# A change to a kernel

A Trainium2 kernel in Tile. Each change is traced through the code before it is run; then its result is given, and at the end why.

## The inputs

From the reference program:

~~~python
D_MODEL = 1024
BATCH = 1
SEQ = 1024
DEPTH = 2
PLE_DIM = 256
ROPE_THETA = 500000.0
MAX_POS_OFFSET = 4096
A_HEAD_DIM = 64
A_HEADS = D_MODEL // (2 * A_HEAD_DIM)
A_ROT = A_HEAD_DIM // 4
A_PATTERNS = ((128, 1), (512, 4), (2048, 16))
B_HEADS = D_MODEL // 128
B_Q_LORA = 3 * D_MODEL // 8
B_KV_LORA = D_MODEL // 4
B_NOPE = 64
B_ROPE = 32
B_V = 64
C_HEAD_DIM = 64
C_HEADS = D_MODEL // (2 * C_HEAD_DIM)
C_ROT = C_HEAD_DIM // 4
D_FF = 256 * math.ceil(8 * D_MODEL / 3 / 256)
CONV_WIDTH = 3
Q_BLOCK = 128
LN_EPS = 1e-5
RMS_EPS = 1e-6
NEG_INF = -1e30
N_AB = (DEPTH + 1) // 2
N_C = DEPTH // 2
ALPHA = (2 * DEPTH) ** 0.25
BETA = (8 * DEPTH) ** -0.25
A_WIDTH = A_HEADS * A_HEAD_DIM
AB_IN = 3 * A_WIDTH + B_Q_LORA + B_KV_LORA + B_ROPE
AB_MIX = A_WIDTH + B_HEADS * B_V
C_QK = C_HEADS * 2 * C_HEAD_DIM
C_MIX = C_HEADS * 2 * C_HEAD_DIM
kernel_name = "hybrid_dilated_mla_diff_encoder"
~~~

The reference program's inputs, by name, type and shape:

~~~text
x: float32 [1, 1024, 1024]
p: float32 [2, 1, 1024, 256]
positions: int32 [1, 1024]
ab_w_in: float32 [1, 1024, 2208]
ab_q_norm: float32 [1, 384]
ab_w_q_up: float32 [1, 384, 768]
ab_kv_norm: float32 [1, 256]
ab_w_kv_up: float32 [1, 256, 1024]
ab_w_out: float32 [1, 1024, 1024]
c_w_qkv: float32 [1, 1024, 3072]
c_lambda: float32 [1, 4, 64]
c_subln: float32 [1, 128]
c_w_out: float32 [1, 1024, 1024]
ln_mix_g: float32 [2, 1024]
ln_mix_b: float32 [2, 1024]
ffn_w_gate: float32 [2, 1024, 2816]
ffn_w_up: float32 [2, 1024, 2816]
ffn_conv_w: float32 [2, 3, 2816]
ffn_conv_b: float32 [2, 2816]
ffn_w_down: float32 [2, 2816, 1024]
ln_ffn_g: float32 [2, 1024]
ln_ffn_b: float32 [2, 1024]
ple_w_gate: float32 [2, 1024, 1024]
ple_w_proj: float32 [2, 256, 1024]
~~~

## The kernel

This version passes the check below. Parts that the changes do not touch are left out, as marked.

~~~python
import math
from contextlib import ExitStack
import concourse.bass as bass
import concourse.tile as tile
from concourse import bass_utils, mybir
from concourse._compat import with_exitstack
F32 = mybir.dt.float32
F32R = mybir.dt.float32r
I32 = mybir.dt.int32
AF = mybir.ActivationFunctionType
ALU = mybir.AluOpType
AX = mybir.AxisListType
P = 128
NT = 8
NK = 8
NF = 22
# ... lines 17 to 22 left out
PE_SLOTS = ((15, 5, 0), (6, 1, 0))
# ... lines 24 to 26 left out
def tile_hybrid_encoder(
    ctx: ExitStack,
    tc: tile.TileContext,
    x_in: bass.AP,
# ... lines 31 to 51 left out
    w_gate: bass.AP,
    w_up: bass.AP,
# ... lines 54 to 56 left out
    w_pp: bass.AP,
    out: bass.AP,
):
    nc = tc.nc
    cp = ctx.enter_context(tc.tile_pool(name="cp", bufs=1))
    sm = ctx.enter_context(tc.tile_pool(name="sm", bufs=6))
    up = ctx.enter_context(tc.tile_pool(name="up", bufs=N_UNITS))
    ps = ctx.enter_context(tc.tile_pool(name="ps", bufs=2, space=bass.MemoryType.PSUM))
    dr = ctx.enter_context(tc.tile_pool(name="dr", bufs=1, space=bass.MemoryType.DRAM))
    count = [0]
    def nm(s):
        count[0] += 1
        return f"{s}_{count[0]}"
    def unit(s, shape, dt=F32):
        return up.tile(shape, dt, tag="u", name=nm(s))
    def runit(s, shape):
# ... lines 73 to 84 stand in the diff
    def new_region(kb):
        if region[0] is not None:
            region[0].close()
        region[0] = Region(kb)
    def rtile(s, shape, dt=F32R):
        return region[0].tile(s, shape, dt)
    def small(s, shape, dt=F32, bufs=6):
        return sm.tile(shape, dt, tag=s, name=nm(s), bufs=bufs)
    def mid1(s, shape, dt=F32, tag="nat"):
        return sm.tile(shape, dt, tag=tag, name=nm(s), bufs=3 if tag == "nat" else 2)
    def mid2(s, shape, dt=F32):
        return sm.tile(shape, dt, tag="mid2", name=nm(s), bufs=4)
    def big(s, shape, dt=F32):
        return sm.tile(shape, dt, tag="big", name=nm(s), bufs=1)
    def bank(s):
        return ps.tile([P, 512], F32, tag="b", name=nm(s), bufs=4)
    def banks2(s):
        return ps.tile([P, 1024], F32, tag="s", name=nm(s), bufs=2)
# ... lines 103 to 110 left out
    def lo_part(lo, src, hi):
        nc.vector.tensor_tensor(lo, src, f32(hi), op=ALU.subtract)
    def split(raw, h, l, hi=None, lo=None):
        if hi is nc.scalar:
            nc.scalar.copy(h, raw)
        else:
            pool_copy(h, raw)
        (lo or nc.vector).tensor_tensor(l, raw, f32(h), op=ALU.subtract)
    def load_split(dram, shape, s, make=runit, hi=None, lo=None):
        r = region[0].raw(s + "r", shape)
        nc.sync.dma_start(out=r, in_=dram)
        h, l = make(s + "h", shape), make(s + "l", shape)
        split(r, h, l, hi, lo)
# ... lines 124 to 142 left out
    def rope_tables():
# ... lines 144 to 157 left out
        c2 = 1.9350051879882812e-3
        c3 = two_pi - c1 - c2
        res = []
        for quarter, shift in ((0.0, 0.0), (0.25, math.pi / 2)):
            k = mid2("k", shp)
# ... lines 163 to 165 left out
            nc.vector.tensor_scalar(k, k, big_c, None, op0=ALU.subtract)
            for j, c in enumerate((c1, c2, c3)):
# ... lines 168 to 172 left out
            res.append(r)
# ... lines 174 to 181 left out
    def rope(src, dst, c2, s2, n, half):
        shp = [P, n, 2 * half]
        t1 = small("rope1", shp, bufs=2)
        t2 = small("rope2", shp, bufs=2)
        cb = c2.unsqueeze(1).to_broadcast(shp)
        sb = s2.unsqueeze(1).to_broadcast(shp)
        eng = nc.gpsimd
        eng.tensor_tensor(t1, src, cb, op=ALU.mult)
# ... lines 190 to 196 left out
    convt = cp.tile([P, 2, NF, 4], F32, name="convt")
# ... lines 198 to 201 left out
    def constants():
# ... lines 203 to 212 left out
        nc.vector.tensor_tensor(neglam, lam2[:, 1:2], lam2[:, 0:1], op=ALU.subtract)
        nc.vector.tensor_scalar(neglam, neglam, LAM_INIT, None, op0=ALU.subtract)
    mix = [dr.tile([NK, P, 1024], F32, name=f"mix{i}") for i in range(2)]
    pes = [dr.tile([NT, P, 1024], F32, name=f"pes{i}") for i in range(2)]
    xres = dr.tile([NT, P, 1024], F32, name="xres")
    xmid = [dr.tile([NT, P, 1024], F32, name=f"xmid{i}") for i in range(2)]
    gated = [dr.tile([NF, P, 1024], F32, name=f"gated{i}") for i in range(2)]
    def transposed(xn, put):
        for b in range(2):
            pt = blocks(bank("xt"))
            for j in range(4):
                k = 4 * b + j
                transpose(pt[:, j, :], xn[:, k * P:(k + 1) * P])
            put(b, pt)
    class XTok:
        def __init__(self):
            self.h, self.l, self.raw = [None] * NT, [None] * NT, {}
        def put(self, t, xn):
            self.h[t] = runit("xth", [P, NK, P])
            self.l[t] = runit("xtl", [P, NK, P])
            def put(b, pt):
                h, l = self.h[t][:, 4 * b:4 * b + 4, :], self.l[t][:, 4 * b:4 * b + 4, :]
                nc.scalar.copy(h, pt)
                lo_part(l, pt, h)
            transposed(xn, put)
        def begin(self, t, blk):
            raw = unit("x0r", [P, NK, P])
            self.h[t], self.l[t] = runit("xth", [P, NK, P]), runit("xtl", [P, NK, P])
            blk.w = []
            for i in range(4):
                ks = slice(2 * i, 2 * i + 2)
                nc.sync.dma_start(out=raw[:, ks], in_=xT_in[t, :, ks])
                blk.load_part(i, True)
                nc.scalar.copy(self.h[t][:, ks], raw[:, ks])
                lo_part(self.l[t][:, ks], raw[:, ks], self.h[t][:, ks])
        def load(self, t):
            self.raw[t] = unit("x0r", [P, NK, P])
            nc.sync.dma_start(out=self.raw[t], in_=xT_in[t])
        def split(self, t):
            self.h[t], self.l[t] = runit("xth", [P, NK, P]), runit("xtl", [P, NK, P])
            raw = self.raw.pop(t)
            nc.scalar.copy(self.h[t], raw)
            lo_part(self.l[t], raw, self.h[t])
        def tok(self, k, t):
            return self.h[t][:, k, :], self.l[t][:, k, :]
    def add(o, a, b, op=ALU.add, eng=None):
        (eng or nc.vector).tensor_tensor(f32(o), f32(a), f32(b), op=op)
    def split_value(v, h, l, hi=None):
        if hi is nc.gpsimd:
            pool_copy(h, v)
        else:
            nc.scalar.copy(h, v)
        lo_part(l, v, h)
    class XSeven:
        def __init__(self):
            self.h, self.l, self.t2 = {}, {}, None
        def make(self, name, n=2):
            for x in (self.h, self.l):
                x.setdefault(name, []).extend(runit("x" + name, [P, 2, 512]) for _ in range(n))
        def put(self, t, xn):
            if t == 0:
                self.make("b00")
                self.make("b10")
            if t == 4:
                self.make("t1")
                self.make("b11")
                self.t2 = [unit("t2", [P, 2, 512]) for _ in range(2)]
            if t >= 4:
                t1 = mid2("t1", [P, 4, P])
            def put(b, pt):
                for j in range(2):
                    src, at = pt[:, 2 * j:2 * j + 2, :], (slice(None), slice(None), tk(t))
                    if t < 4 or b == 1:
                        name = ("b00" if b == 0 else "b10") if t < 4 else "b11"
                        h, l = self.h[name][j][at], self.l[name][j][at]
                        nc.scalar.copy(h, src)
                        lo_part(l, src, h)
                    v = t1[:, 2 * j:2 * j + 2, :] if t >= 4 else None
                    if t >= 4 and b == 0:
                        add(v, src, self.h["b00"][j][at], ALU.subtract)
                        add(v, v, self.l["b00"][j][at], ALU.subtract)
                        split_value(v, self.h["t1"][j][at], self.l["t1"][j][at])
# ... lines 295 to 315 stand in the diff
        def __init__(self):
            self.h = [runit("pth", [P, 4, 256]) for _ in range(2)]
            self.l = [runit("ptl", [P, 4, 256]) for _ in range(2)]
        def put(self, t, pr):
            sl = slice((t % 2) * P, (t % 2) * P + P)
            def put(b, pt):
                nc.scalar.copy(self.h[b][:, :, sl], pt)
                lo_part(self.l[b][:, :, sl], pt, self.h[b][:, :, sl])
            transposed(pr, put)
        def terms(self):
            return [(k, self.h[k // 4][:, k % 4, :], self.l[k // 4][:, k % 4, :]) for k in range(NK)]
    class PTA:
        def __init__(self, t):
            self.hf, self.base = t // 4, (t % 4) // 2
            self.h = [runit("pth", [P, 4, 256]), runit("pth", [P, 3, 256])]
# ... lines 331 to 334 left out
        def put(self, t, e):
            sl = slice((t % 2) * P, (t % 2) * P + P)
            lo, n = other_tiles(t)
            for x, first, blk, m in ((0, 0, 0, 4), (1, 4, lo - self.base, n)):
                pt = blocks(bank("xt"))
                for j in range(m):
                    transpose(pt[:, j, :], e[:, (first + j) * P:(first + j + 1) * P])
                h, l = self.h[x][:, blk:blk + m, sl], self.l[x][:, blk:blk + m, sl]
                nc.scalar.copy(h, pt[:, 0:m, :])
                lo_part(l, pt[:, 0:m, :], h)
# ... lines 345 to 347 left out
    def other_tiles(t):
        lo, hi = max(t % 4 - 1, 0), min(t % 4 + 1, 3)
        return lo, hi - lo + 1
    def exp_rows(dst, s, negmax, l):
        nc.scalar.activation(dst, s, AF.Exp, bias=negmax, scale=1.0, accum_out=l)
    def av_pair(vat, odd, pt, oT, q4):
        po = bank("av")[:, 0:256]
        terms = pt.terms()
        for n, (k, h, l) in enumerate(terms):
            nc.tensor.matmul(po, lhsT=vat(k), rhs=h, start=n == 0, stop=False)
            nc.tensor.matmul(po, lhsT=vat(k), rhs=l, start=False, stop=n == len(terms) - 1)
        m, c = (slice(64, 128), slice(0, 64)) if odd else (slice(0, 64), slice(64, 128))
        tmp = mid1("avt", [P, 256], tag="avt")
        nc.scalar.copy(tmp[m, :], po[c, :])
        nc.vector.tensor_tensor(oT[m, q4 * 256:q4 * 256 + 256], po[m, :], tmp[m, :], op=ALU.add)
    class Plan:
        def __init__(self):
            self.at = {}
        def add(self, slot, place, *steps):
            self.at.setdefault((slot, place), []).extend(steps)
        def spread(self, steps, first, last):
            n = last - first + 1
            for j, step in enumerate(steps):
                self.add(first + j * n // len(steps), "mid", step)
        def run(self, slot, place):
            for step in self.at.get((slot, place), ()):
                step()
    def pipeline(items, plan):
        n = len(items)
        items[0].prep()
        items[1].prep()
        items[2].prep()
        plan.run(-1, "first")
        items[0].a()
        plan.run(-1, "last")
        pending = None
        for i in range(n):
            plan.run(i, "first")
            if i + 1 < n:
                items[i + 1].a()
            if i + 3 < n:
                items[i + 3].prep()
            plan.run(i, "mid")
            if pending is not None:
                pending.c()
                pending = None
            items[i].b()
            if items[i].t % 2 == 1:
                pending = items[i]
            plan.run(i, "last")
        pending.c()
    class Block64:
        def __init__(self, xt, wdram, is_a):
            self.xt, self.wdram, self.is_a = xt, wdram, is_a
# ... lines 402 to 404 left out
        def load(self, idle=False):
            self.w = []
            for i in range(4):
                self.load_part(i, idle or self.is_a)
        def load_part(self, i, idle):
            if idle:
                hi, lo = nc.gpsimd if i % 2 else nc.scalar, nc.vector
            else:
                hi, lo = nc.gpsimd, nc.gpsimd if i else nc.vector
# ... lines 414 to 420 left out
        def project(self, t, lag=1):
# ... lines 422 to 428 left out
            for k in range(NK):
                xh, xl = self.xt.tok(k, t)
                wh, wl = self.w[k // 2]
# ... lines 432 to 475 left out
    class ItemA:
# ... lines 477 to 509 left out
        def c(self):
            if self.j == 0 and self.t == 1:
                self.st["oT"] = unit("oT", [P, 1024])
            oT = self.st["oT"]
# ... lines 514 to 517 left out
    class BlockB:
# ... lines 519 to 523 left out
        def steps(self):
            out = []
            if self.pr % 2 == 0:
                out += [self.g.load] + [lambda t=t: self.g.project(t) for t in range(NT)]
            out.append(self.load)
            out += [lambda t=t: self.project(t) for t in range(NT)]
            return out
        def load(self):
            self.w = self.cT.gain_split(w_kvup[self.pr], [P, 2, 256], 3, "wk")
# ... lines 533 to 562 left out
    class GroupB:
# ... lines 564 to 566 left out
        def load(self):
            self.w = (self.cT.gain_split(w_qup[self.g, :, 0:2, :], [P, 2, 384], 0, "wq")
                      + self.cT.gain_split(w_qup[self.g, :, 2:3, :], [P, 1, 384], 2, "wq"))
# ... lines 570 to 608 left out
    class Latent:
# ... lines 610 to 629 left out
        def load(self, n, dram):
            self.w = [load_split(dram[:, 2 * i:2 * i + 2, :], [P, 2, n], "wb", rtile, nc.gpsimd if i % 2 else nc.scalar) for i in range(4)]
        def steps(self):
            out = [lambda t=t: self.project(t, 384) for t in range(NT)]
            out += [lambda: self.load(288, w_ckv)]
            out += [lambda t=t: self.project(t, 288) for t in range(NT)]
            out += [self.turn]
            return out
        def project(self, t, n):
# ... lines 639 to 645 left out
            for k in range(NK):
                xh, xl = self.xt.tok(k, t)
                wh, wl = self.w[k // 2]
# ... lines 649 to 673 left out
    class ItemC:
# ... lines 675 to 696 left out
        def c(self):
            oT = self.st["oT"]
# ... lines 699 to 758 left out
    def last_plan(plan, i, first, end):
        w, wp, pp = [], [], []
        def load():
            new_region(4)
            for k in range(2):
                wp.append(load_split(w_pp[i, k], [P, 1024], "wp", rtile))
                pp.append(load_split(pT_in[i, :, k, :], [P, 1024], "pp", rtile if k == 0 else runit))
# ... lines 766 to 776 left out
        mid, late, hold = PE_SLOTS[i]
        plan.add(first - 1, "mid", load)
        for t in range(NT):
            for n in range(2):
                j = 2 * t + n
                slot = end if j >= 16 - hold else first + j * mid // (16 - hold)
                plan.add(slot, "mid", lambda t=t, n=n: project(t, n))
        for k in range(NK):
            plan.add(first + late + k * (end - first - late) // NK, "mid", lambda k=k: weight(k))
        mt = MixTiles(i)
        plan.add(end - MT_SLOT[i], "mid", lambda: mt.seven(0))
        return w, mt
    def mixer_ab(xt):
        mask = big("mask", [P, 1664])
        st = {}
        last = {}
        def sink(i):
            def f(oT):
                if i < 7:
                    nc.sync.dma_start(out=mix[0][i], in_=oT)
                last["oT"] = oT
            return f
        ablk = [Block64(xt, w_a[i], True) for i in range(4)]
        new_region(3)
        xt.begin(0, ablk[0])
        for t in range(1, 4):
            xt.load(t)
        xt.split(1)
        rope_tables()
        for t in range(NT):
            if t + 4 < NT:
                xt.load(t + 4)
# ... lines 809 to 812 left out
            if t + 2 < NT:
                xt.split(t + 2)
            ablk[0].project(t, 2)
        ablk[0].keys(NT - 2)
        cT = Latent(xt)
        grp = [GroupB(cT, g) for g in range(2)]
        bblk = [BlockB(cT, grp[i // 2], i) for i in range(4)]
        items, plan = [], Plan()
        for i in range(4):
            sti = {"sink": sink(i)}
            items += [ItemA(ablk[i], j, t, mask, sti) for j in range(2) for t in range(NT)]
            if i < 3:
                ablk[i + 1].plan(plan, 16 * i - 1, 2)
            else:
                plan.add(16 * i - 1, "mid", lambda: cT.load(384, w_cq))
                plan.spread(cT.steps() + bblk[0].steps(), 16 * i, 16 * i + 13)
                plan.add(16 * i + 14, "mid", lambda: bblk[0].keys(NT - 1))
        for i in range(4):
            sti = {"sink": sink(4 + i)}
            items += [ItemB(bblk[i], j, t, sti) for j in range(2) for t in range(NT)]
            if i < 3:
                plan.spread(bblk[i + 1].steps(), 64 + 16 * i, 64 + 16 * i + 13)
                plan.add(64 + 16 * i + 14, "mid", lambda i=i: bblk[i + 1].keys(NT - 1))
            else:
                w, mt = last_plan(plan, 0, 112, 127)
        plan.add(-1, "first", lambda: ablk[0].keys(NT - 1))
        plan.add(-1, "last", lambda: ablk[1].load(True), lambda: ablk[1].project(0))
        pipeline(items, plan)
        return w, mt, last["oT"]
    def mixer_c(xt, late):
        new_region(3)
        oT2 = big("oT2", [P, 2, 1024])
        last = {}
        def sink(i):
            def f(oT):
                if i < 7:
                    nc.sync.dma_start(out=mix[1][i], in_=oT)
                last["oT"] = oT
            return f
        blk = [Block64(xt, w_c[i], False) for i in range(8)]
        blk[0].load(True)
        for t in range(NT):
            blk[0].project(t, 2)
            if t == 1:
                late()
        blk[0].keys(NT - 2)
        items, plan = [], Plan()
        for i in range(8):
            sti = {"sink": sink(i), "oT": oT2[:, i % 2, :] if i < 7 else unit("oT", [P, 1024])}
            items += [ItemC(blk[i], t, sti) for t in range(NT)]
            if i < 7:
                blk[i + 1].plan(plan, 8 * i - 1, 1)
            else:
                w, mt = last_plan(plan, 1, 56, 63)
        plan.add(-1, "first", lambda: blk[0].keys(NT - 1))
# ... lines 868 to 874 stand in the diff
            if t < NT:
                if t not in m:
                    mt.seven(t)
                mt.last(t, oT)
# ... lines 879 to 939 stand in the diff
                self.o["a00"], self.two = s[:, 0:512], s[:, 512:1024]
            else:
                self.o[name] = self.two if name == "s2" else bank("pb")
            wh, wl = self.w.h[name], self.w.l[name]
            for k in range(4):
                xh, xl = self.xt.tok(self.X[name], k)
                mm3(self.o[name], wh[:, k, :], wl[:, k, :], xh, xl, k == 0, k == 3)
        def read(self):
            def plus(o, a, name):
                nc.vector.tensor_tensor(o, a, self.o[name], op=ALU.add)
# ... lines 950 to 956 stand in the diff
                if name == "m":
                    self.m = mid2("m", [P, 512])
                    nc.scalar.copy(self.m, self.o["a00"])
                elif name == "u2":
                    u = unit("u", [P, 2, 512])
                    self.u2, self.u3 = u[:, 0, :], u[:, 1, :]
# ... lines 963 to 975 stand in the diff
                elif name == "c01":
                    plus(self.u2, self.u2, "s4")
                    self.c01 = self.u2
                had.discard(name)
# ... lines 980 to 991 stand in the diff
                nc.vector.scalar_tensor_tensor(c[:, to:to + n], src, cw[:, j:j + 1], c[:, to:to + n],
# ... lines 993 to 1002 stand in the diff
                if name == "c10":
                    gate(f + nh, 1, pr.c10, pr.c11)
                if name == "c01":
                    gate(f, 0, pr.c00, pr.c01)
            else:
                if name == ("c00" if f else "c01"):
                    times(0, 0, pr.c00)
                if name == "c10":
                    times(1, 0, pr.c10)
                    times(1, 1, pr.c11)
                    spill(1, f + nh)
                if name == "c01":
                    times(0, 1, pr.c01)
                    spill(0, f)
        def finished(n):
            if n >= 0:
# ... lines 1019 to 1073 stand in the diff
        def load(n):
            f = fs[n]
            out = []
            for dram, hi in ((w_down[i, f], nc.gpsimd), (gated[i][f], nc.scalar)):
                v = unit("dr", [P, 1024]) if n < 2 * GRP else region[0].raw("dr", [P, 1024])
                nc.sync.dma_start(out=v, in_=dram)
                h, l = runit("dh", [P, 1024]), runit("dl", [P, 1024])
# ... lines 1081 to 1086 stand in the diff
                    before(t)
                for n in range(2):
                    sl = slice(512 * n, 512 * n + 512)
                    po = bank("pd")
                    for a, (wh, wl, gh, gl) in enumerate(group):
                        mm3(po, gh[:, t * P:(t + 1) * P], gl[:, t * P:(t + 1) * P], wh[:, sl], wl[:, sl],
                            a == 0, a == len(group) - 1)
                    if first:
                        nc.vector.scalar_tensor_tensor(xns[t][:, sl], xns[t][:, sl], ALPHA, po,
# ... lines 1096 to 1108 stand in the diff
            for a in range(n + 2 * GRP, n + 3 * GRP):
                if a < NF:
                    load(a)
            if n + GRP >= NF:
                before = prefetch()
            down([ready.pop(a) for a in range(n, n + GRP)], n == 0, before)
    class Embedding:
        def __init__(self, i, xns, sink):
            self.i, self.xns, self.sink = i, xns, sink
            self.w, self.st, self.rows = [], {}, {}
        def load(self):
            for k in range(NK):
                self.w.append(load_split(w_ple[self.i, k], [P, 1024], "wg", rtile if k < 3 else runit, nc.scalar,
                                         nc.gpsimd if k % 2 else nc.vector))
            self.ln = LN(ln_fg[self.i], ln_fb[self.i])
            def before(t):
                if t == 2:
                    self.stats(0, False)
                if t == 5:
                    self.apply(0)
                if t == 6:
                    self.stats(1, False)
                if t == 7:
                    self.turn(0)
            return before
        def stats(self, t, pin=True):
            if t < NT:
                pe = unit("pe", [P, 1024])
                nc.sync.dma_start(out=pe, in_=pes[self.i][t])
                self.st[t] = (pe,)
                self.rows[t] = self.ln.stats(self.xns[t], pin)
        def apply(self, t):
            if t < NT:
                self.ln.apply(self.xns[t], self.rows.pop(t), True)
# ... lines 1143 to 1145 left out
        def turn(self, t):
            if t < NT:
                tt = XTok()
                tt.put(t, self.xns[t])
                self.st[t] += (tt,)
        def linear(self, t):
            pe, tt = self.st.pop(t)
            xn = self.xns[t]
            sg = unit("sg", [P, 1024])
            pg = banks2("pg")
            for n in range(2):
                sl = slice(512 * n, 512 * n + 512)
                for k in range(NK):
                    xh, xl = tt.tok(k, t)
                    wh, wl = self.w[k]
                    mm3(pg[:, sl], xh, xl, wh[:, sl], wl[:, sl], k == 0, k == NK - 1)
                nc.scalar.activation(sg[:, sl], pg[:, sl], AF.Sigmoid)
                nc.vector.tensor_tensor(sg[:, sl], sg[:, sl], pe[:, sl], op=ALU.mult)
                (nc.vector if t == NT - 1 else nc.gpsimd).tensor_tensor(xn[:, sl], xn[:, sl], sg[:, sl], op=ALU.add)
                if n == 0:
                    self.turn(t + 1)
        def run(self):
            self.apply(1)
            for t in range(NT):
                self.norm(t + 2)
                self.linear(t)
                if t:
                    self.sink(t - 1, self.xns[t - 1])
            return lambda: self.sink(NT - 1, self.xns[NT - 1])
    xt = XTok()
    for i in range(2):
        if i == 0:
            w, mt, oT = mixer_ab(xt)
        else:
# ... lines 1180 to 1186 stand in the diff
                nc.sync.dma_start(out=xres[t], in_=xn)
                xt.put(t, xn)
        else:
# ... lines 1190 to 1196 stand in the diff
    late()
    region[0].close()
_INVF_A = [1.0, 0.193922758102417, 0.03760603070259094, 0.00729266507551074, 0.001414213445968926,
           0.00027424818836152554, 5.3182957344688475e-05, 1.0313385246263351e-05]
_INVF_B = [1.0, 0.44036662578582764, 0.193922758102417, 0.08539710193872452, 0.03760603070259094,
           0.016560440883040428, 0.00729266507551074, 0.0032114461064338684, 0.001414213445968926,
           0.0006227724370546639, 0.00027424818836152554, 0.00012076974235242233, 5.3182957344688475e-05,
           2.3419997887685895e-05, 1.0313385246263351e-05, 4.541670477919979e-06]
def _even_odd(a):
    import numpy as np
    return np.concatenate([a[0::2], a[1::2]], 0)
def _layout(inputs):
    import numpy as np
    g = {k: np.asarray(v) for k, v in inputs.items()}
    a = {}
# ... lines 1212 to 1223 left out
    def ktiles(w):
        return w.reshape(-1, 128, w.shape[-1])
    wi = g["ab_w_in"][0]
    blocks = []
    for pr in range(4):
        s = slice(128 * pr, 128 * pr + 128)
        blocks.append(np.concatenate([wi[:, 0:512][:, s], wi[:, 512:1024][:, s], wi[:, 1024:1536][:, s]], 1))
# ... lines 1231 to 1247 left out
    for n, k in (("w_gate", "ffn_w_gate"), ("w_up", "ffn_w_up")):
        a[n] = g[k].reshape(2, 8, 128, 22, 128).transpose(0, 3, 2, 1, 4)
    cw = np.concatenate([g["ffn_conv_w"], g["ffn_conv_b"][:, None, :]], 1)
    a["conv"] = cw.reshape(2, 4, 22, 128).transpose(3, 0, 2, 1)
# ... lines 1252 to 1254 left out
    return {k: np.ascontiguousarray(v) for k, v in a.items()}
def kernel(**inputs):
# ... lines 1257 to 1262 left out
    for name, a in _layout(inputs).items():
        arrays[f"in_{name}_dram"] = a
        args.append(nc.dram_tensor(f"in_{name}_dram", a.shape, _mybir.dt.from_np(a.dtype), kind="ExternalInput").ap())
    args.append(nc.dram_tensor("out_0_dram", (8, 128, 1024), F32, kind="ExternalOutput").ap())
# ... lines 1267 to 1270 left out
~~~

## The check

Each version is built for the chip and then run in the instruction-level simulator with its race detector on. The run must end, and the outputs must be finite and agree with the reference within bounds. A version can fail by a data race, a semaphore race, a deadlock, NaN or inf, wrong values, a read of memory that it has not written, or a refusal by the build. The simulator fills memory that was never written with NaN and refuses most reads of bytes that still belong to an earlier tile. Tile gives a tile its slot at its first write; tiles of one tag take their slots in the order in which the code first writes them, while other ready work may be reordered; a deadlock over slots is found when the kernel is built.

## Change 1, to the kernel above

~~~diff
--- before.py
+++ after.py
@@ -73,12 +73,12 @@
         return unit(s, shape, F32R)
     class Region:
         def __init__(self, kb):
-            self.cm = tc.tile_pool(name=nm("rg"), bufs={2: 16, 3: 8, 4: 6}[kb])
+            self.cm = tc.tile_pool(name=nm("rg"), bufs=8 if kb == 3 else 6)
             self.pool = self.cm.__enter__()
         def tile(self, s, shape, dt=F32R):
             return self.pool.tile(shape, dt, tag="r", name=nm(s))
-        def raw(self, s, shape):
-            return self.pool.tile(shape, F32, tag="raw", name=nm(s), bufs=2)
+        def raw(self, s, shape, dt=F32):
+            return self.pool.tile(shape, dt, tag="raw", name=nm(s), bufs=2)
         def close(self):
             self.cm.__exit__(None, None, None)
     region = [None]
@@ -295,21 +295,21 @@
                     if t >= 4 and b == 1:
                         add(self.t2[j][at], src, v, ALU.subtract)
             transposed(xn, put)
-        def finish(self):
-            for j in range(2):
-                for n in ("t2", "t3", "t4"):
-                    self.make(n, 1)
-                h, l = ({n: x[j] for n, x in d.items() if len(x) > j} for d in (self.h, self.l))
-                t2 = self.t2[j]
-                t3, t4 = unit("t3", [P, 2, 512]), unit("t4", [P, 2, 512])
-                split_value(t2, h["t2"], l["t2"])
-                add(t3, t2, h["b00"], ALU.subtract)
-                add(t4, h["b10"], t2, ALU.subtract)
-                add(t3, t3, l["b00"], ALU.subtract, nc.gpsimd)
-                add(t4, t4, l["b10"])
+        def finish(self, j, temps):
+            for n in ("t2", "t3", "t4"):
+                self.make(n, 1)
+            h, l = ({n: x[j] for n, x in d.items() if len(x) > j} for d in (self.h, self.l))
+            t2, (t3, t4) = self.t2[j], temps
+            add(t3, t2, h["b00"], ALU.subtract)
+            add(t3, t3, l["b00"], ALU.subtract, nc.gpsimd)
+            add(t4, h["b10"], t2, ALU.subtract)
+            add(t4, t4, l["b10"], ALU.add, nc.gpsimd)
+            split_value(t2, h["t2"], l["t2"])
+            self.t2[j] = None
+            def step():
+                split_value(t3, h["t3"], l["t3"])
                 split_value(t4, h["t4"], l["t4"])
-                split_value(t3, h["t3"], l["t3"])
-            self.t2 = None
+            return step
         def tok(self, name, k):
             return self.h[name][k // 2][:, k % 2, :], self.l[name][k // 2][:, k % 2, :]
     class PT:
@@ -868,7 +868,7 @@
         plan.add(-1, "last", lambda: blk[1].load(True), lambda: blk[1].project(0))
         pipeline(items, plan)
         return w, mt, last["oT"]
-    def out_proj(i, w, mt, oT, xsrc, xt):
+    def out_proj(i, w, mt, oT, xsrc, xt, early):
         ln = LN(ln_mg[i], ln_mb[i])
         xns, m = [], mt.m
         def load(t):
@@ -879,61 +879,71 @@
         def residual(t):
             xns.append(unit("xn", [P, 1024]))
             nc.sync.dma_start(out=xns[t], in_=xsrc[t])
-        def linear(t):
+        def linear(t, beside):
             mh, ml = m.pop(t)
             xr = xns[t]
             for n in range(2):
                 sl = slice(512 * n, 512 * n + 512)
                 po = bank("po")
                 for k in range(NK):
+                    if n == 1 and k == NK // 2:
+                        beside()
                     mm3(po, mh[:, k, :], ml[:, k, :], w[k][0][:, sl], w[k][1][:, sl], k == 0, k == NK - 1)
                 nc.vector.scalar_tensor_tensor(xr[:, sl], xr[:, sl], ALPHA, po, op0=ALU.mult, op1=ALU.add)
         load(0)
         for t in range(NT):
             residual(t)
             load(t + 1)
-            linear(t)
-            if t:
-                xt.put(t - 1, xns[t - 1])
-            ln(xns[t], t == NT - 1)
+            if t == NT - 1:
+                early(0)
+                def beside():
+                    xt.put(t - 1, xns[t - 1])
+                    early(1)
+                linear(t, beside)
+            else:
+                linear(t, lambda: None)
+                if t:
+                    xt.put(t - 1, xns[t - 1])
+            ln(xns[t], t >= NT - 2)
             nc.sync.dma_start(out=xmid[i][t], in_=xns[t])
         return lambda: xt.put(NT - 1, xns[NT - 1])
     class Weights:
         def __init__(self, dram, f):
             self.dram, self.f = dram, f
-            self.r = None
+            self.v, self.h, self.l = {}, {}, {}
         def load(self):
             self.r = [unit("wf", [P, NK, P]) for _ in range(2)]
             for r, f in zip(self.r, (self.f, self.f + NF // 2)):
                 nc.sync.dma_start(out=r, in_=self.dram[f])
-        def steps(self, make=None):
-            def sums():
-                (a00, a01), (a10, a11) = ((r[:, 0:4, :], r[:, 4:8, :]) for r in self.r)
-                if make:
-                    s1, s2, s3, s4 = (make("ws", [P, 4, P], F32) for _ in range(4))
-                else:
-                    s12, s34 = (unit("ws", [P, 2, 4, P]) for _ in range(2))
-                    s1, s2, s3, s4 = s12[:, 0], s12[:, 1], s34[:, 0], s34[:, 1]
-                add(s1, a10, a11, ALU.add, nc.gpsimd)
-                add(s3, a00, a10, ALU.subtract, nc.gpsimd)
-                add(s2, s1, a00, ALU.subtract)
-                add(s4, a01, s2, ALU.subtract)
-                self.v = {"a00": a00, "a01": a01, "a11": a11, "s1": s1, "s2": s2, "s3": s3, "s4": s4}
-                self.h, self.l = {}, {}
-            def part(name, hi):
-                def f():
-                    self.h[name], self.l[name] = rtile("wh", [P, 4, P]), rtile("wl", [P, 4, P])
-                    split_value(self.v[name], self.h[name], self.l[name], hi)
-                return f
-            return [sums] + [part(n, hi) for n, hi in (
-                ("a00", None), ("s2", None), ("s3", nc.gpsimd), ("s1", None), ("a01", nc.gpsimd), ("a11", nc.gpsimd), ("s4", None))]
+            self.v["a00"], self.v["a01"] = self.r[0][:, 0:4, :], self.r[0][:, 4:8, :]
+        def sums(self, eng=None):
+            (a00, a01), (a10, a11) = ((r[:, 0:4, :], r[:, 4:8, :]) for r in self.r)
+            s12, s34 = (unit("ws", [P, 2, 4, P]) for _ in range(2))
+            s1, s2, s3, s4 = s12[:, 0], s12[:, 1], s34[:, 0], s34[:, 1]
+            add(s1, a10, a11, ALU.add, nc.gpsimd)
+            add(s2, s1, a00, ALU.subtract, eng)
+            add(s4, a01, s2, ALU.subtract, eng)
+            add(s3, a00, a10, ALU.subtract, nc.gpsimd)
+            self.v.update({"a11": a11, "s1": s1, "s2": s2, "s3": s3, "s4": s4})
+        HI = {"s3", "a01", "a11"}
+        def split(self, name, raw=None):
+            raw = name in ("a00", "a01") if raw is None else raw
+            hl = region[0].raw("w", [P, 2, 4, P], F32R) if raw else rtile("w", [P, 2, 4, P])
+            self.h[name], self.l[name] = hl[:, 0], hl[:, 1]
+            split_value(self.v[name], hl[:, 0], hl[:, 1], nc.gpsimd if name in self.HI else None)
+        def steps(self):
+            return [self.sums] + [lambda n=n: self.split(n) for n in Products.ORDER]
     class Products:
         ORDER = ("a00", "s2", "s3", "s1", "a01", "a11", "s4")
         X = {"a00": "b00", "s2": "t2", "s3": "t3", "s1": "t1", "a01": "b10", "a11": "t4", "s4": "b11"}
         def __init__(self, w, xt):
-            self.w, self.xt, self.o = w, xt, {}
+            self.w, self.xt, self.o, self.c00 = w, xt, {}, None
+            self.ahead = False
             self.sums = [("m", ("a00",)), ("u2", ("s2",)), ("u3", ("s3",)), ("c11", ("s1",)), ("c00", ("a01",)),
                          ("c10", ("a11",)), ("c01", ("s4",))]
+        def go_ahead(self, c00):
+            self.ahead, self.c00 = True, c00
+            self.sums.insert(0, ("k5", ("s1",)))
         def product(self, name):
             if name == "a00":
                 s = banks2("pa")
@@ -950,7 +960,7 @@
             out = []
             had = set(x for x, _ in self.sums)
             for name, need in list(self.sums):
-                before = {"m": (), "u2": ("m",), "u3": ("u2",), "c11": ("u3",), "c00": ("u2",), "c10": ("u3", "c11"),
+                before = {"m": (), "u2": ("m",), "u3": ("u2",), "c11": ("u3",), "c00": ("m",) if self.ahead else ("u2",), "c10": ("u3", "c11"), "k5": (),
                           "c01": ("c11",)}[name]
                 if any(x not in self.o for x in need) or any(x in had for x in before):
                     continue
@@ -963,13 +973,20 @@
                     plus(self.u2, self.m, "s2")
                 elif name == "u3":
                     plus(self.u3, self.u2, "s3")
+                elif name == "k5":
+                    self.c11 = mid2("c11", [P, 512])
+                    nc.scalar.copy(self.c11, self.o["s1"])
+                elif name == "c11" and self.ahead:
+                    nc.gpsimd.tensor_tensor(self.u2, self.u2, self.c11, op=ALU.add)
+                    nc.vector.tensor_tensor(self.c11, self.u3, self.c11, op=ALU.add)
                 elif name == "c11":
                     self.c11 = mid2("c11", [P, 512])
                     plus(self.c11, self.u3, "s1")
                     plus(self.u2, self.u2, "s1")
                 elif name == "c00":
-                    plus(self.m, self.m, "a01")
-                    self.c00 = self.m
+                    if self.c00 is None:
+                        self.c00 = self.m
+                    plus(self.c00, self.m, "a01")
                 elif name == "c10":
                     plus(self.u3, self.u3, "a11")
                     self.c10 = self.u3
@@ -980,12 +997,24 @@
                 out.append(name)
             self.sums = [x for x in self.sums if x[0] in had]
             return out
-    def ffn(i, xt, late, prefetch):
+    def ffn_weights(i):
+        return [Weights((w_gate, w_up)[m % 2][i], m // 2) for m in range(NF)]
+    def ffn_early(w):
+        def early(n):
+            if n == 0:
+                w[0].load()
+                w[1].load()
+            else:
+                w[0].split("a00")
+                w[0].split("a01")
+        return early
+    def ffn(i, w, xt, late, prefetch):
         nh = NF // 2
-        w = [Weights((w_gate, w_up)[m % 2][i], m // 2) for m in range(NF)]
-        c2 = big("c", [P, 2, 1024])
+        late_c = []
+        def new_c():
+            late_c.append(big("c", [P, 2, 1024]))
         def gate(f, n, even, odd):
-            c, cw = c2[:, n, :], convt[:, i, f, :]
+            c, cw = late_c[0][:, n, :], convt[:, i, f, :]
             for to, src in ((0, even), (512, odd)):
                 nc.scalar.activation(c[:, to:to + 512], src, AF.Identity, bias=cw[:, 3:4], scale=cw[:, 1:2])
             for j, to, src, n in ((0, 1, odd[:, 0:511], 511), (2, 0, odd, 512), (0, 512, even, 512), (2, 512, even[:, 1:512], 511)):
@@ -993,10 +1022,10 @@
                                                op0=ALU.mult, op1=ALU.add)
             nc.scalar.activation(c, c, AF.Gelu_apprx_tanh)
         def times(n, odd, u):
-            c = c2[:, n, 512 * odd:512 * odd + 512]
+            c = late_c[0][:, n, 512 * odd:512 * odd + 512]
             nc.vector.tensor_tensor(c, c, u, op=ALU.mult)
         def spill(n, f):
-            nc.sync.dma_start(out=gated[i][f], in_=c2[:, n, :])
+            nc.sync.dma_start(out=gated[i][f], in_=late_c[0][:, n, :])
         def use(pr, m, name):
             f = m // 2
             if m % 2 == 0:
@@ -1019,55 +1048,6 @@
                 m = order[n][0]
                 for name in pr[m].read():
                     use(pr[m], m, name)
-        new_region(2)
-        w[0].load()
-        w[1].load()
-        pr = [Products(w[m], xt) for m in range(NF)]
-        steps = [w[m].steps(rtile) for m in range(2)]
-        for j in range(2):
-            steps[0][j]()
-        steps[0][5]()
-        for j in range(2):
-            steps[1][j]()
-        steps[1][5]()
-        order = [(0, "a00"), (0, "a01"), (1, "a00"), (1, "a01"), (0, "s1"), (1, "s1"), (0, "s2"), (1, "s2"), (0, "s3"), (1, "s3"),
-                 (0, "a11"), (1, "a11"), (0, "s4"), (1, "s4")]
-        for m in range(2, NF):
-            order += [(m, name) for name in Products.ORDER]
-        n2 = {"s1": 4, "s2": 2, "s3": 3, "a11": 6, "s4": 7}
-        for n, (m, name) in enumerate(order):
-            pr[m].product(name)
-            finished(n - 1)
-            if n == 1:
-                late()
-                for q in ("s1", "s2"):
-                    for a in range(2):
-                        steps[a][n2[q]]()
-                xt.finish()
-            if n == 4:
-                w[2].load()
-                w[3].load()
-            if n in (5, 6, 7):
-                q = ("s3", "a11", "s4")[n - 5]
-                for a in range(2):
-                    steps[a][n2[q]]()
-            if n == 8:
-                steps.append(w[2].steps())
-                todo = list(steps[2])
-            if 8 <= n < 14:
-                for step in todo[:2]:
-                    step()
-                todo = todo[2:]
-            if m >= 2 and m + 1 < NF:
-                j = Products.ORDER.index(name)
-                if j == 0:
-                    steps.append(w[m + 1].steps())
-                    steps[-1][0]()
-                    if m + 2 < NF:
-                        w[m + 2].load()
-                steps[-1][j + 1]()
-        finished(len(order) - 1)
-        new_region(4)
         xns = []
         fs = [f for p in range(nh) for f in (p, p + nh)]
         ready = {}
@@ -1081,6 +1061,71 @@
                 split_value(v, h, l, hi)
                 out += [h, l]
             ready[n] = out
+        def before_down(j):
+            if j in (0, 1):
+                load(j)
+            if j in (2, 3):
+                for t in range(4 * (j - 2), 4 * (j - 2) + 4):
+                    xns.append(unit("xn", [P, 1024]))
+                    nc.sync.dma_start(out=xns[t], in_=xmid[i][t])
+            if j in (4, 5):
+                load(j - 2)
+        pr = [Products(w[m], xt) for m in range(NF)]
+        order = [(0, "a00"), (0, "a01"), (1, "a00"), (1, "a01")]
+        order += [(m, name) for name in ("s1", "s4", "s2", "s3", "a11") for m in range(2)]
+        order += [(m, name) for m in range(2, NF) for name in Products.ORDER]
+        w[0].sums(nc.gpsimd)
+        w[1].split("a00", False)
+        w[1].split("a01", False)
+        w[1].sums(nc.gpsimd)
+        first = [None] * 2
+        todo = []
+        for n, (m, name) in enumerate(order):
+            finished(n - 1)
+            pr[m].product(name)
+            if n == 1:
+                c00 = unit("c00", [P, 2, 512])
+                for a in range(2):
+                    pr[a].go_ahead(c00[:, a])
+                w[0].split("s1")
+                w[1].split("s1")
+            if n == 2:
+                late()
+                new_c()
+                c2 = late_c[0]
+                first[0] = xt.finish(0, [c2[:, a, :].rearrange("p (k q) -> p k q", k=2) for a in range(2)])
+            if n == 3:
+                w[0].split("s4")
+                w[1].split("s4")
+                w[0].split("s2", True)
+                w[1].split("s2", True)
+            if n == 4:
+                first[1] = xt.finish(1, [unit("t", [P, 2, 512]) for _ in range(2)])
+            if n == 5:
+                w[0].split("s3")
+                first[0]()
+                w[1].split("s3")
+                first[1]()
+            if n == 6:
+                w[0].split("a11")
+                w[1].split("a11")
+                w[2].load()
+            if n == 7:
+                w[3].load()
+                todo = w[2].steps()
+            for _ in range({8: 1, 10: 2, 11: 1, 12: 1, 13: 3}.get(n, 0)):
+                todo.pop(0)()
+            if m >= 2 and m + 1 < NF:
+                j = Products.ORDER.index(name)
+                if j == 0:
+                    todo = w[m + 1].steps()
+                    todo[0]()
+                    if m + 2 < NF:
+                        w[m + 2].load()
+                todo[j + 1]()
+            if m == NF - 1:
+                before_down(Products.ORDER.index(name))
+        finished(len(order) - 1)
         def down(group, first, before=None):
             for t in range(NT):
                 if before:
@@ -1096,13 +1141,6 @@
                                                        op0=ALU.mult, op1=ALU.add)
                     else:
                         nc.vector.tensor_tensor(xns[t][:, sl], xns[t][:, sl], po, op=ALU.add)
-        load(0)
-        load(1)
-        for t in range(NT):
-            xns.append(unit("xn", [P, 1024]))
-            nc.sync.dma_start(out=xns[t], in_=xmid[i][t])
-        load(2)
-        load(3)
         yield xns
         before = None
         for n in range(0, NF, GRP):
@@ -1180,7 +1218,8 @@
             tc.keep_in_program_order(nc.scalar.preload_act_table_set("natural_log_exp_and_others"))
             w, mt, oT = mixer_c(xt, late)
         xh = XSeven()
-        late = out_proj(i, w, mt, oT, x_in if i == 0 else xres, xh)
+        wf = ffn_weights(i)
+        late = out_proj(i, w, mt, oT, x_in if i == 0 else xres, xh, ffn_early(wf))
         if i == 0:
             xt = XTok()
             def sink(t, xn):
@@ -1190,7 +1229,7 @@
             def sink(t, xn):
                 for n in range(2):
                     nc.sync.dma_start(out=out[t, :, 512 * n:512 * n + 512], in_=xn[:, 512 * n:512 * n + 512])
-        work = ffn(i, xh, late, lambda: emb.load())
+        work = ffn(i, wf, xh, late, lambda: emb.load())
         emb = Embedding(i, next(work), sink)
         next(work, None)
         late = emb.run()
~~~

### Trace

Step 1. Inventory.
- `Region`: `bufs=8 if kb == 3 else 6`; the 16-slot kind goes; `raw` gains a dtype.
- `XSeven.finish`: runs per half `j`, on given temporaries, and returns a deferred step that splits t3 and t4.
- `out_proj`: `early(0)` and `beside` at t = 7; LN's second argument is true from t = 6.
- `Weights`: paired [P,2,4,P] F32R tiles in tag "r" or "raw"; sums in units.
- `Products`: `go_ahead`, a "k5" entry, and c00 in a separate unit.
- `ffn`: weights come from outside; `big("c")` is made late; `new_region(2)` and `new_region(4)` go; new order; `finished` stands before `product`; down loads move into the last m.
- Caller: passes `wf`.

Step 2. Which region serves the ffn? `last_plan` calls `new_region(4)` and nothing reopens it before the ffn, so tag "r" has 6 slots and "raw" has 2. A pair tile is 2*4*128*4 = 4096 bytes, the size of the [P,1024] tiles already there. The old 16 slots of 2 KiB took 32 KiB; 6*4 + 2*4 KiB is also 32 KiB. The space does not grow.

Step 3. Can the "raw" order deadlock? First writes: w0.a00, w0.a01 (`early(1)`), then w0.s2 and w1.s2 at n = 3. Products (0,a00) and (0,a01) are emitted at n = 0 and 1, so both slots free first. w2.a00 is split at n = 10, after (0,s2) at n = 8; w2.a01 at n = 13, after (1,s2) at n = 9. In the steady state w3.a00 comes after `product` of (2,a00) in the same trip, and w3.a01 after (2,a01) at j = 4. Every slot wanted is freed by an instruction emitted earlier.

Step 4. The same for "r", 6 slots. w1.a00, w1.a01, w0.s1, w1.s1, w0.s4, w1.s4 fill six once out_proj's weights are finished with. w0.s3 at n = 5 takes the slot of w1.a00 (n = 2), and w1.s3 that of w1.a01 (n = 3). w0.a11 and w1.a11 at n = 6 need the s1 slots of n = 4 and n = 5. w2.s2 at n = 10 follows (0,s4) of n = 6; w2.s3 at n = 11 follows (1,s4) of n = 7; w2.s1 at n = 12 follows (0,s3) of n = 10; w2.a11 and w2.s4 at n = 13 follow (1,s3) of n = 11 and (0,a11) of n = 12. The margin is exact but closed. The counts {8:1, 10:2, 11:1, 12:1, 13:3} sum to 8, the length of `steps()`: one sums and seven splits.

Step 5. Is each split written before its product? s1 is split at n = 1 and used at 4; s4 and s2 are split at 3 and used at 6 and 8; s3 at 5, used at 10; a11 at 6, used at 12. w1.a00 and a01 are split before the loop. `split` reads `self.v`: a00 and a01 are set by `load`, the rest by `sums`, which both run before n = 0. `early(0)` precedes `early(1)`, so w0.v exists there.

Step 6. X operands. a00 and a01 read b00 and b10, complete after put(3). s1 and s4 read t1 and b11, which need put(7): `late()` runs at n = 2, the first reader is n = 4. t2 needs both halves: finish(0) at n = 2, finish(1) at n = 4, read at n = 8. t3 and t4 are split by `first[0]()` and `first[1]()` at n = 5, read at n = 10 and 12. In `finish(0)` `make(n, 1)` leaves one entry per list; the filter `len(x) > j` admits j = 0, then j = 1 after the second call.

Step 7. The temporaries of half 0 are views of `c2`: [P,1024] rearranged to [P,2,512], matching t2. Does gate overwrite them before the deferred split? The split is emitted at n = 5; the first gate follows c01 of pr0, in finished(10) at n = 11. Tile orders that write after the reads. `big` has one buffer, whose earlier tile, mask or oT2, served the mixer that ended before.

Step 8. Arithmetic with `ahead`. finished(0) at n = 1 runs "m" before `go_ahead`, harmlessly. finished(1) makes c00 = m + a01 in the new unit, leaving m intact for u2 = m + s2. "k5" copies s1 to c11; after u3, u2 += c11, then c11 = u3 + c11. c01 = u2 + s4 and c10 = u3 + a11. These are the old sums. The gpsimd add reads u2 and c11, both SBUF, which that engine needs since it cannot reach PSUM by the Trainium skill's PSUM page. The overwrite of c11 waits for the gpsimd read through Tile's tracking.

Step 9. c01 now comes before c10. pr0: gate(0,0) in finished(10). pr1, f = 0: `times(0, 0, …)` fires at c01 in finished(11), then times(0,1) and spill. c10: gate(11,1) in finished(12), times and spill in finished(13). Gate precedes times in each half.

Step 10. PSUM tag "b", 4 slots: a01 of pr0 is read at n = 2, before `late()` takes two. By n = 6 a01 of pr1 and both s1 are read, because `finished(n - 1)` stands before the product. Two s4 wait while s3 and s3' take the other two; finished(10) frees s3 and s4. Tag "s" holds the two a00 pairs until finished(8) and finished(9), and the next a00 is n = 14. In out_proj `beside` puts transposes amid an open po group, but in other banks, since live tiles share none; first_mm clears only its own bank, as the Trainium skill's PSUM page has it.

Step 11. mid2, 4 slots: m0, t1 of late (short), m1, c11 of pr0 and pr1 make four; m0 ends with u2 at finished(8), and the next m is finished(14). Closed.

Step 12. Units, whose number stands in left-out lines. At n = 10: 28 XSeven, w2 raws 2 and sums 2, w3 raws 2, c00 1, u 2: 37. The old code at its n = 9 holds 28 + 6 + 2 = 36. At out_proj t = 7 four wf are added, after m[6] and oT have gone. In written order one slot more than the old ffn count is wanted; whether the pool has it the printed lines do not tell, though other phases also fix its size.

Step 13. Early down loads at m = 21. load(0) reads gated[0], spilled at m = 1; load(2) reads gated[1], spilled at m = 3. b00's four units are freed at j = 0, t2's at j = 1, so unit counts fall below 37. xns reaches 8 at j = 3, before `yield xns`. load(4) and later use "raw" after w21's products; Embedding's six "r" tiles follow them too.

Step 14. `beside` at t = 7 puts xns[6], normalised in the trip before; `late` puts xns[7] after LN(7). All eight puts occur once.

Step 15. Weighing. No ordering, value or legality fault was found. The riskiest new access is t3 and t4 kept in the c tile, closed by `first[0]()` at n = 5, ahead of the first gate at n = 11. The remaining doubt is the unit count, which would show as a deadlock at build. The forecast is a pass.

Verdict before the run: it passes the check (chance of passing: 80 in 100).

### Result

The version passed the check. It also gave the right result on a Trainium2 chip.

## Why change 1 passed

A near version deadlocked:

~~~text
DeadlockException: Deadlock detected!
Tile lngb_3241_15138 (needed by I-15139, InstDMACopy from kernel.py::711) is waiting for a slot of tag 'big' of pool 'sm' (bufs=1); all of that tag's slots are held by c_2480_10451.
Tile pb_2517_10620 (needed by I-10621, InstMatmult from kernel.py::126) is waiting for a slot of tag 'b' of pool 'ps' (bufs=4); all of that tag's slots are held by pb_2493_10492, pb_2502_10519, pb_2505_10546, pb_2510_10569.
Tile w_2525_10688 (needed by I-10689, InstTensorCopy from kernel.py::264) is waiting for a slot of tag 'r' of pool 'rg_2079' (bufs=6); all of that tag's slots are held by w_2503_10532, w_2504_10539, w_2506_10559, w_2507_10562, w_2519_10636, w_2522_10664.
[cut]
~~~

From that version to this one:

~~~diff
--- before.py
+++ after.py
@@ -939,6 +939,10 @@
         def __init__(self, w, xt):
             self.w, self.xt, self.o, self.c00 = w, xt, {}, None
+            self.ahead = False
             self.sums = [("m", ("a00",)), ("u2", ("s2",)), ("u3", ("s3",)), ("c11", ("s1",)), ("c00", ("a01",)),
                          ("c10", ("a11",)), ("c01", ("s4",))]
+        def go_ahead(self, c00):
+            self.ahead, self.c00 = True, c00
+            self.sums.insert(0, ("k5", ("s1",)))
         def product(self, name):
             if name == "a00":
@@ -957,5 +961,5 @@
             had = set(x for x, _ in self.sums)
             for name, need in list(self.sums):
-                before = {"m": (), "u2": ("m",), "u3": ("u2",), "c11": ("u3",), "c00": ("m",) if self.c00 is not None else ("u2",), "c10": ("u3", "c11"),
+                before = {"m": (), "u2": ("m",), "u3": ("u2",), "c11": ("u3",), "c00": ("m",) if self.ahead else ("u2",), "c10": ("u3", "c11"), "k5": (),
                           "c01": ("c11",)}[name]
                 if any(x not in self.o for x in need) or any(x in had for x in before):
@@ -970,4 +974,10 @@
                 elif name == "u3":
                     plus(self.u3, self.u2, "s3")
+                elif name == "k5":
+                    self.c11 = mid2("c11", [P, 512])
+                    nc.scalar.copy(self.c11, self.o["s1"])
+                elif name == "c11" and self.ahead:
+                    nc.gpsimd.tensor_tensor(self.u2, self.u2, self.c11, op=ALU.add)
+                    nc.vector.tensor_tensor(self.c11, self.u3, self.c11, op=ALU.add)
                 elif name == "c11":
                     self.c11 = mid2("c11", [P, 512])
@@ -1076,5 +1086,6 @@
             if n == 1:
                 c00 = unit("c00", [P, 2, 512])
-                pr[0].c00, pr[1].c00 = c00[:, 0], c00[:, 1]
+                for a in range(2):
+                    pr[a].go_ahead(c00[:, a])
                 w[0].split("s1")
                 w[1].split("s1")
~~~

The new order puts `s1` (n = 4, 5) and `s4` (n = 6, 7) of both products ahead of `s3`. Each takes a bank from `bank("pb")`, tag "b", `bufs=4`. The `s4` read needs `"c01": ("c11",)`, `c11` needs `u3`, and `u3` needs the `s3` product. If nothing reads `s1` before `u3`, four banks are held when `(0, "s3")` asks for a fifth.

The near version shows that circle. `pb_2517_10620` waits while `pb_2493`, `pb_2502`, `pb_2505` and `pb_2510` hold all four slots; the name numbers fit the emission order (eight names of `finish(1, …)` lie between 2493 and 2502), so these are the two `s1` and the two `s4`, and `pb_2517` is the bank of `(0, "s3")`. `w_2525` waiting on tag "r" and `lngb_3241` waiting on `c_2480` are likely consequences: weights not yet multiplied keep their slots, and the gate tile is not finished.

In the passing version `go_ahead` inserts `("k5", ("s1",))` with `"k5": ()`. Then `nc.scalar.copy(self.c11, self.o["s1"])` runs in `finished(4)` and `finished(5)`, at n = 5 and 6, so both `s1` banks come free for the two `s3`. Later `c11` adds from SBUF, which also lets gpsimd do the `u2` sum. The deciding rule, four slots against the read prerequisites, comes from the code; the message confirms it.

The trace in hindsight. The forecast was right. Step 10 decided it: "both s1 are read" by n = 6, leaving two banks for `s3`. It gives the place of `finished` as the reason and does not name `k5`, which step 8 does describe; without `k5` that call reads nothing from `s1`. Step 15 ranked the c-tile views riskiest, while the near run broke on the banks.

Step 7 says "mask or oT2" is the earlier `big` tile; the message shows an `lngb` tile in that tag, and `out_proj` builds an `LN` too, so the earlier tile is likely `lngb` (those lines are left out). The 37 units of step 12 recount, as do the slot trips of steps 3 and 4. The pass shows that the unit count does not deadlock.

To carry over. When products are reordered so that one is issued before the sum that frees its PSUM bank, count the banks held at each product and check that some read with no later product as prerequisite frees one before the slots run out.
